# A change to a kernel

A Trainium2 kernel in Tile. Each change is traced through the code before it is run; then its result is given, and at the end why.

## The inputs

From the reference program:

~~~python
D_MODEL = 1024
BATCH = 1
SEQ = 1024
DEPTH = 1
HEAD_DIM = 64
POOL_WINDOWS = (2, 4, 8, 16)
POOL_GROUPS = 4
POOL_GROUP_DIM = D_MODEL // 16
POOL_WIDTH = POOL_GROUPS * POOL_GROUP_DIM
N_Q_HEADS = D_MODEL // 128
N_KV_HEADS = 2
Q_PER_KV = N_Q_HEADS // N_KV_HEADS
WINDOW = 128
ATTN_BLOCK = 128
ATTN_WIDTH = N_Q_HEADS * HEAD_DIM
KV_WIDTH = N_KV_HEADS * HEAD_DIM
CHUNK = 128
SGU_GROUPS = 4
SGU_GROUP_DIM = D_MODEL // 16
SGU_WIDTH = SGU_GROUPS * SGU_GROUP_DIM
N_BRANCHES = 3
IN_COLS = POOL_WIDTH + ATTN_WIDTH + 2 * KV_WIDTH + 2 * SGU_WIDTH + N_BRANCHES * D_MODEL
D_FF = 2816
CONV_WIDTH = 3
ROPE_THETA = 10000.0
EPS = 1e-6
kernel_name = "hybrid_pool_swa_sgu_convffn"
_first_inputs = setup_inputs
_narrow_inputs = setup_inputs
~~~

The reference program's inputs, by name, type and shape:

~~~text
x: float32 [1, 1024, 1024]
positions: int32 [1, 1024]
norm1: float32 [1, 1024]
w_in: float32 [1, 1024, 4608]
q_norm: float32 [1, 64]
k_norm: float32 [1, 64]
sinks: float32 [1, 8]
w_pool: float32 [1, 4, 64, 64]
pool_scale: float32 [1, 256]
sgu_v_norm: float32 [1, 64]
w_s: float32 [1, 4, 128, 128]
b_s: float32 [1, 4, 128]
w_proj_a: float32 [1, 256, 1024]
w_proj_b: float32 [1, 512, 1024]
w_proj_c: float32 [1, 256, 1024]
w_out: float32 [1, 1024, 1024]
norm2: float32 [1, 1024]
w_up: float32 [1, 1024, 5632]
conv_w: float32 [1, 3, 5632]
conv_b: float32 [1, 5632]
w_down: float32 [1, 2816, 1024]
~~~

## The kernel

This version passes the check below. Parts that the changes do not touch are left out, as marked.

~~~python
from contextlib import nullcontext
import concourse.bass as bass
import concourse.tile as tile
from concourse import mybir
F32 = mybir.dt.float32
F32R = mybir.dt.float32r
I32 = mybir.dt.int32
AF = mybir.ActivationFunctionType
ALU = mybir.AluOpType
AX = mybir.AxisListType
P = 128
S = 1024
D = 1024
T = 512
KD = D // P
NT = T // P
D_FF = 2816
NC_FF = D_FF // P
HD = 64
NQ = 8
EPS = 1e-6
NEG = -1.0e30
RT_D = 32.0
MAGIC = 12582912.0
TWO_PI_PARTS = (6.28125, 0.0019340515136718750, 1.2552365660667419e-06, 2.2851054714033646e-11)
PI_F = 3.1415925
C_ID, C_MASK, C_RC, C_FREQ, C_INVW = 0, 128, 384, 416, 448
C_N = 450
HK = KD // 2
KEPT = ("hh", "x", "sm2", "rs", "ss", "ssx", "raw", "w")
N_PRE = 7
def trunk_kernel(tc, x, positions, norm1, w_in, q_norm, k_norm, sinks, w_pool, pool_scale,
                 sgu_v_norm, w_s, b_s, w_proj_a, w_proj_b, w_proj_c, w_out, norm2,
                 w_up, conv_w, conv_b, w_down, cst_d, out, dbg=None, stop=None):
    nc = tc.nc
    act, dve, pe, pool, sp = nc.scalar, nc.vector, nc.tensor, nc.gpsimd, nc.sync
    x, out = x[0], out[0]
    w_in, w_pool, w_s, w_up, w_down = w_in[0], w_pool[0], w_s[0], w_up[0], w_down[0]
    w_proj_a, w_proj_b, w_proj_c, w_out = w_proj_a[0], w_proj_b[0], w_proj_c[0], w_out[0]
    def f(ap):
        return ap.bitcast(F32)
    def dump(name, ap):
        if dbg and name in dbg:
            sp.dma_start(dbg[name], ap)
    dp_cm = tc.tile_pool(name="spill", bufs=1, space=bass.MemoryType.DRAM)
    dp = dp_cm.__enter__()
    kp_cm = tc.tile_pool(name="keep", bufs=1)
    kp = kp_cm.__enter__()
    mp_cm = tc.tile_pool(name="main", bufs=1)
    mp = mp_cm.__enter__()
    psm_cm = tc.tile_pool(name="psm", bufs=1, space=bass.MemoryType.PSUM)
    psm = psm_cm.__enter__()
    uid = [0]
    def slot(tag, bufs, shape, dt, pl=None):
        uid[0] += 1
        return (pl or (kp if tag in KEPT else mp)).tile(shape, dt, tag=tag, name=f"{tag}_{uid[0]}", bufs=bufs)
    def mm_ps(shape=(P, T), dt=F32):
        return slot("mm", 4, list(shape), dt, psm)
    def at_ps(shape=(P, 2, T), dt=F32):
        return slot("at", 2, list(shape), dt, psm)
    def raw(shape):
        return slot("raw", 3, shape, F32)
    def sm2(n=T, dt=F32):
        return slot("sm2", 5, [P, n], dt)
    def t4(shape, dt=F32):
        return slot("t4", 8, shape, dt)
    def split(hi, lo, src):
        split.last = act.activation(hi, src, AF.Copy).ins
        dve.tensor_tensor(lo, src, f(hi), ALU.subtract)
    def split_scaled(hi, lo, src, s):
        act.activation(hi, src, AF.Copy, scale=s)
        dve.scalar_tensor_tensor(lo, src, s, f(hi), ALU.mult, ALU.subtract)
    cA = kp.tile([P, 128 + 16 + 176], F32, name="cA")
    ident = cA[:, 0:128]
    g1c, g2c = cA[:, 128:136], cA[:, 136:144]
    cvc = cA[:, 144:320]
    p1_cm = tc.tile_pool(name="ph1", bufs=1)
    p1 = p1_cm.__enter__()
    cst = p1.tile([P, C_N - 82], F32, name="cst")
    sp.dma_start(ident, cst_d[:, 0:128])
    ck = lambda a, n: cst[:, a - 128 : a - 128 + n]
    mask = ck(C_MASK, 256)
    xs = {}
    def load_x(t):
        xs[t] = [slot("x", 4, [P, D], F32) for _ in range(NT)]
        for i in range(NT):
            r = t * T + i * P
            sp.dma_start(xs[t][i], x[r : r + P, :])
    load_x(0)
    g1row = sm2(P)[0:22, :]
    for dst, src in ((0, norm1), (8, norm2), (16, pool_scale)):
        n = src.shape[1] // P
        sp.dma_start(g1row[dst : dst + n, :], src.rearrange("o (r c) -> (o r) c", c=P))
    sp.dma_start(g1row[18:22, :], b_s[0])
    cB = p1.tile([P, 6 + 8], F32, name="cB")
    pscale, bsc, posf = cB[:, 0:2], cB[:, 2:6], cB[:, 6:14]
    def newton(y, v, z):
        dve.tensor_scalar(y.bitcast(I32), v.bitcast(I32), -0.5, float(0x5F3759DF), ALU.mult, ALU.add)
        for it in range(3):
            dve.tensor_tensor(z, y, y, ALU.mult)
            dve.scalar_tensor_tensor(z, z, -0.5, v, ALU.mult, ALU.mult)
            dve.scalar_tensor_tensor(y, z, 1.5, y, ALU.add, ALU.mult)
    def rsqrt(ss, n, inv, mul=None, y=None):
        w = slot("rs", 4, [P, 3, 16], F32)
        v, y_, z = (w[:, j, 0:n] for j in range(3))
        y = y_ if y is None else y
        dve.tensor_scalar(v, ss, inv, EPS, ALU.mult, ALU.add)
        newton(y, v, z)
        if mul is not None:
            dve.tensor_scalar(y, y, mul, None, ALU.mult)
        return y
    clock = [0.0]
    tasks = []
    def tick():
        again = True
        while again:
            again = False
            for tk in list(tasks):
                if tk[0] <= clock[0] and tk in tasks:
                    step(tk)
                    again = True
    def step(tk):
        try:
            tk[0] = clock[0] + (next(tk[1]) or 0.0)
        except StopIteration:
            tasks.remove(tk)
    def spawn(gen, after=0.0):
        tk = [clock[0] + after, gen]
        tasks.append(tk)
        return tk
    def need(tk):
        while tk in tasks:
            step(tk)
    def three(ps, a, b, first, last, n=T):
        pe.matmul(ps, a(0), b(0), start=first, stop=False)
        pe.matmul(ps, a(0), b(1), start=False, stop=False)
        r = pe.matmul(ps, a(1), b(0), start=False, stop=last)
        clock[0] += 3 * n * 0.216 / 512
        return r
    def transposed(dst, k, srcs, gcol, ps):
        for i in range(NT):
            pe.transpose(ps[:, i * P : (i + 1) * P], srcs[i], ident)
        clock[0] += 0.45
        split_scaled(dst[k][:, 0, :], dst[k][:, 1, :], ps, gcol[:, k : k + 1])
    def sumsq(ss, i, j, src):
        junk = sm2()
        act.activation(junk, src, AF.Square, accum_out=ss[:, 2 * i + j : 2 * i + j + 1])
    def rstd_of(ss, i0, n):
        w = slot("rs", 4, [P, 3, 16], F32)
        v, y, z = (w[:, j, 0:n] for j in range(3))
        sv = ss.rearrange("p (i j) -> p i j", j=2)
        dve.scalar_tensor_tensor(v, sv[:, i0 : i0 + n, 0], D * EPS, sv[:, i0 : i0 + n, 1], ALU.add, ALU.add)
        newton(y, v, z)
        return y
    def norm_x(t, i):
        ss = slot("ss", 3, [P, 16], F32)[:, 0:8]
        sumsq(ss, 0, 0, xs[t][i][:, 0:T])
        if t == 0 and i == NT - 1:
            xh = xs[t][i][:, T:]
            dve.tensor_tensor_reduce(sm2(), xh, xh, 1.0, 0.0, ALU.mult, ALU.add, ss[:, 1:2])
        else:
            sumsq(ss, 0, 1, xs[t][i][:, T:])
        rs = rstd_of(ss, 0, 1)
        return dve.tensor_scalar(xs[t][i], xs[t][i], rs, RT_D, ALU.mult, ALU.mult)
    def new_h():
        return [t[:, k] for t in [slot("hh", 2, [P, HK, 2, T], F32R) for _ in range(2)] for k in range(HK)]
    for i in range(NT):
        normed = norm_x(0, i)
    pa = mm_ps()
    pe.transpose(pa[:, 0:22], g1row, ident[0:22, 0:22])
    act.activation(cA[:, 128:144], pa[:, 0:16], AF.Copy)
    act.activation(cB[:, 0:6], pa[:, 16:22], AF.Copy)
    h = new_h()
    pst = [mm_ps() for _ in range(4)]
# ... lines 175 to 178 left out
    def tok_stream(w, c0, n, nk):
        spk = T // n
        for kb in range(0, nk, 2 * spk):
            rw = raw([P, 2 * spk, n])
            last_raw[0] = sp.dma_start(rw, w[kb * P : (kb + 2 * spk) * P, c0 : c0 + n].rearrange("(k p) c -> p k c", p=P))
            for s2 in range(2):
                wt = slot("wa", 3, [P, 2, spk, n], F32R, p1)
                split(wt[:, 0], wt[:, 1], rw[:, s2 * spk : (s2 + 1) * spk, :])
                yield [(lambda e, wt=wt, q=q: wt[:, e, q, :]) for q in range(spk)]
    class Stream:
        def __init__(self, w, c0, n, nk, behind=None):
            self.gen, self.n, self.nk, self.behind = tok_stream(w, c0, n, nk), n, nk, behind
            self.nxt = None
            self.take()
        def take(self):
            got = self.nxt
            with tc.issue_after(self.behind) if self.behind else nullcontext():
                self.nxt = next(self.gen, None)
            return got
    def tok_major(src, st, evac, ahead=None):
        n, nk = st.n, st.nk
        ps = [mm_ps() for _ in range(NT)]
        k, after = 0, None
        while k < nk:
            wts = st.take()
            if st.nxt is None and ahead:
                after = Stream(*ahead)
            for wt in wts:
                for i in range(NT):
                    three(ps[i][:, 0:n], lambda e: src[k][:, e, i * P : (i + 1) * P], wt, k == 0, k == nk - 1, n)
                k += 1
                if k < nk:
                    tick()
        for i in range(NT):
            evac(i, ps[i][:, 0:n])
        return after
    def w_gran(w, c0):
        rw = raw([P, KD, P])
        sp.dma_start(rw, w[:, c0 : c0 + P].rearrange("(k p) c -> p k c", p=P))
        hi = slot("w", 4, [P, KD, P], F32R)
        lo = slot("w", 4, [P, KD, P], F32R)
        split(hi, lo, rw)
        return (hi, lo)
    def chan_major(ps, wt, src):
        nk = len(src)
        for k in range(nk):
            r = three(ps, lambda e: wt[e][:, k, :], lambda e: src[k][:, e, :], k == 0, k == nk - 1)
            if k == 3:
                tick()
        tick()
        return r
    identr = p1.tile([P, P], F32R, name="identr")
    wpool = p1.tile([P, 2, 2, P], F32R, name="wpool")
    wsT = p1.tile([P, 2, 4, P], F32R, name="wsT")
    kT = p1.tile([P, 4, 5 * P], F32R, name="kT")
    vT = p1.tile([P, 5, 2, 2, HD], F32R, name="vT")
    tabs = p1.tile([P, 2, 2 * NT, 32], F32, name="tabs")
    hist = p1.tile([P, 2, 16], F32, name="hist")
    act.activation(identr, ident, AF.Copy)
    pool.memset(f(kT[:, :, 0:P]), 0.0)
    pool.memset(hist, 0.0)
    gains = p1.tile([P, 3, HD], F32, name="gains")
    sink_t = p1.tile([P, 4 * NQ], F32, name="sink_t")[:, 0:NQ]
    def setup_rope():
        with tc.issue_after(last_raw[0].ins):
            sp.dma_start(cst[:, 0 : C_N - 128], cst_d[:, 128:])
            posi = slot("sm2", 5, [8, P], I32)
            sp.dma_start(posi, positions.rearrange("o (r c) -> (o r) c", c=P))
            for i, src in enumerate((q_norm, k_norm, sgu_v_norm)):
                sp.dma_start(gains[:, i, :], src.partition_broadcast(P).rearrange("p o c -> p (o c)"))
            sp.dma_start(sink_t, sinks.partition_broadcast(P).rearrange("p o c -> p (o c)"))
        posf8 = sm2(P)[0:8, :]
        dve.tensor_copy(posf8, posi)
        pp = at_ps()[:, 0, :]
        pe.transpose(pp[:, 0:8], posf8, ident[0:8, 0:8])
        dve.tensor_copy(posf, pp[:, 0:8])
        rope_tables()
    def setup_rest():
        rowc = sm2(2 * P)
        cw = conv_w[0].rearrange("w (r c) -> (w r) c", c=P)
        cb = conv_b[0].rearrange("(r c) -> r c", c=P)
# ... lines 260 to 286 left out
        cs, sn = (tabs[:, q].rearrange("p b f -> p (b f)") for q in range(2))
# ... lines 288 to 300 left out
    def rope(dst, src, b0, nb, n):
        tmp = t4([P, 1024])[:, 0 : nb * n * HD].rearrange("p (b g d) -> p b g d", b=nb, g=n)
        cs, sn = (tabs[:, q, b0 : b0 + nb, :].unsqueeze(2).to_broadcast([P, nb, n, 32]) for q in range(2))
        for lo in (0, 32):
            dve.tensor_tensor(tmp[:, :, :, lo : lo + 32], src[:, :, :, 32 - lo : 64 - lo], sn, ALU.mult)
            dve.tensor_tensor(dst[:, :, :, lo : lo + 32], src[:, :, :, lo : lo + 32], cs, ALU.mult)
        m = lambda a, lo: a.rearrange("p b g d -> p (b g) d")[:, :, lo : lo + 32]
        dve.tensor_tensor(m(dst, 0), m(dst, 0), m(tmp, 0), ALU.subtract)
        dve.tensor_tensor(m(dst, 32), m(dst, 32), m(tmp, 32), ALU.add)
# ... lines 310 to 363 left out
        parts = (1,) if first else (0, 1)
        st = slot("st", 2, [P, 8, NQ], F32)
# ... lines 366 to 391 left out
        def flip(s):
            pt = at_ps([P, 2, 4, P])
            for c in parts:
                for hh in range(4):
                    pe.transpose(pt[:, c, hh, :], s[:, hh, c * P : (c + 1) * P], ident)
            clock[0] += 0.9
            pair = t4([P, 2, 4, P], F32R), t4([P, 2, 4, P], F32R)
            cs = slice(parts[0], 2)
            split(pair[0][:, cs], pair[1][:, cs], pt[:, cs])
            return pair
# ... lines 402 to 425 left out
        v3 = v.rearrange("p b (g c) -> p (b g) c", c=HD)
# ... lines 427 to 437 left out
        ps = at_ps([P, 4, 256])
# ... lines 439 to 446 left out
        ps = at_ps()
# ... lines 448 to 478 left out
    def h_ahead(t, dst):
        for i in range(NT):
            norm_x(t, i)
            yield 3
    def h_flip(t, dst):
        for k2 in range(0, KD, 2):
            ps = at_ps()
            for q in range(2):
                k = k2 + q
                transposed(dst, k, [xs[t][i][:, k * P : (k + 1) * P] for i in range(NT)], g1c, ps[:, q])
            yield 4
    def norm2_flip(x2, ss, dst, gap, psf, lead):
# ... lines 491 to 493 left out
        for j in range(2):
# ... lines 495 to 500 left out
            for k2 in range(0, 4, 2):
                ps = psf()
                for q in range(2):
                    kk = k2 + q
                    k = 4 * j + kk
                    transposed(dst, k, [xn[i][:, kk * P : (kk + 1) * P] for i in range(NT)], g2c, ps[q])
                    plain = sm2()
                    act.activation(plain, ps[q], AF.Copy, scale=g2c[:, k : k + 1])
                    sp.dma_start(h2d[k // 2][:, k % 2, :], plain)
                yield gap
    def up_raw(o, c):
        rw = raw([P, KD, P])
        c0 = o * D_FF + c * P
        sp.dma_start(rw, w_up[:, c0 : c0 + P].rearrange("(k p) c -> p k c", p=P))
        return rw
    def up_split(src, wt):
        split(wt[:, 0], wt[:, 1], src)
        return wt
    def up_early(c):
        g = up_raw(0, c)
        return {n: up_split(a, slot("w", 4, [P, 2, HK, P], F32R)) for n, a in (("P1", g[:, 0:HK, :]), ("P2", g[:, HK:, :]))}
    def proj_ac(n):
        cols = slice(n * P, n * P + P)
        rw = raw([P, 4, P])
        sp.dma_start(rw[:, 0:2, :], w_proj_a[:, cols].rearrange("(k p) c -> p k c", p=P))
        sp.dma_start(rw[:, 2:4, :], w_proj_c[:, cols].rearrange("(k p) c -> p k c", p=P))
        wp = slot("wp", 2, [P, 2, 4, P], F32R)
        split(wp[:, 0], wp[:, 1], rw)
        return wp
    def proj_b(n):
        cols = slice(n * P, n * P + P)
        rw = raw([P, 4, P])
        for g in range(2):
            sp.dma_start(rw[64 * g : 64 * g + 64, :, :], w_proj_b[256 * g : 256 * g + 256, cols].rearrange("(j d) c -> d j c", d=HD))
        wp = slot("wp", 2, [P, 2, 4, P], F32R)
        split(wp[:, 0], wp[:, 1], rw)
        return wp
    def gated(th, wp, k0, src):
        ps = mm_ps()
        nk = len(src)
        for k in range(nk):
            three(ps, lambda e: wp[:, e, k0 + k, :], src[k], k == 0, k == nk - 1)
        return ps
    x2, sss = [], []
    h2d = [dp.tile([P, 2, T], F32, name=f"h2d{k}") for k in range(4)]
    gd = [dp.tile([P, S], F32, name=f"gd{c}") for c in range(NC_FF)]
    mark = [None]
    spawn(setup_rest(), 24)
    st = Stream(w_in, 768, 256, KD, normed.ins)
    for t in range(2):
        kv = t4([P, NT, 256])
        qs = [t4([P, 2, T]) for _ in range(2)]
        st = tok_major(h, st, lambda i, ps: act.activation(kv[:, i, :], ps, AF.Copy), (w_in, 256, T, KD))
        if t == 0:
            setup_rope()
        kvt = spawn(kv_prep(t, kv))
        tick()
        st = tok_major(h, st, lambda i, ps: act.activation(qs[i // 2][:, i % 2, :], ps, AF.Copy), (w_in, 1024, T, KD))
        need(kvt)
        qa = slot("qa", 1, [P, NT, 1024], F32R)
# ... lines 561 to 568 left out
        def ev(i, ps):
            if i == 0:
                with tc.issue_after(split.last):
                    act.preload_act_table(AF.Gelu_apprx_tanh)
            act.activation(v[:, i, :], ps[:, 256:512], AF.Gelu_apprx_tanh)
            act.activation(u[:, i, :], ps[:, 0:256], AF.Gelu_apprx_tanh)
# ... lines 575 to 577 left out
        side = [spawn(sgu(u, v, sg))]
        tick()
        part = slot("part", 1, [P, KD, T], F32)
        mxs = [lambda q, m=m: m[:, q, :] for m in mx]
        sgs = [lambda q, m=m: m[:, q, :] for m in sg]
        qv = qa.rearrange("p b (e j q) -> p b e j q", e=2, j=4)
        ats = [lambda q, j=j: qv[:, :, q, j, :] for j in range(4)]
        pend = []
        att = []
        merged = []
        def finish_unit():
            kind, n, th, wp = pend.pop(0)
            if kind == 0:
                if n == 0:
                    need(side[1]), need(side[2])
                ps = gated(th, wp, 0, mxs)
                dve.scalar_tensor_tensor(part[:, n, :], th, 1.0, ps, ALU.add, ALU.mult)
            elif kind == 1:
                if n == 0:
                    need(side[0])
                ps = gated(th, wp, 2, sgs)
                dve.scalar_tensor_tensor(th, th, 1.0, ps, ALU.add, ALU.mult)
                dve.tensor_tensor(part[:, n, :], part[:, n, :], th, ALU.add)
            else:
                if n == 0:
# ... lines 603 to 606 left out
                dve.scalar_tensor_tensor(th, th, 1.0, ps, ALU.add, ALU.mult)
                dve.tensor_tensor(th, th, part[:, n, :], ALU.add)
                mg = merged[n]
                act.activation(mg[:, 0, :], th, AF.Copy, scale=0.5)
                mark[0] = dve.scalar_tensor_tensor(mg[:, 1, :], th, 0.5, f(mg[:, 0, :]), ALU.mult, ALU.subtract)
        wp = None
        for i, c0 in enumerate(units):
            if i + 1 < len(units):
                wn = w_gran(w_in, units[i + 1])
            else:
# ... lines 617 to 621 left out
            if i >= 2:
                kind, n = ((i - 2) % 2, (i - 2) // 2) if i < 18 else (2, i - 18)
                if kind != 1:
                    wp = proj_b(n) if kind == 2 else proj_ac(n)
            if i == 20 and t == 0:
                load_x(1)
                spawn(h_ahead(1, None))
            if i == 2:
                for q in qt:
                    need(q)
                for b in range(NT):
                    att.append(spawn(attention(t, b, qa, rqs), 4 + 24 * b))
            ps = mm_ps()
            chan_major(ps, wt, h)
            if i < 2:
                side.append(spawn(pooling(t, i, ps, mx)))
            else:
                th = slot("th", 3, [P, T], F32)
                act.activation(th, ps, AF.Tanh, scale=0.5)
                pend.append((kind, n, th, wp))
                if len(pend) > 1:
                    finish_unit()
            wt = wn
        while pend:
            finish_unit()
        while tasks:
            step(tasks[0])
        ss = slot("ssx", 2, [P, 32], F32)[:, 0:8]
        if t == 0:
            h = new_h()
            spawn(h_flip(1, h), 0.1)
        else:
            h2a = new_h()
            spawn(norm2_flip(x2[0], sss[0], h2a, 5, lambda: [a[:, q] for a in [at_ps()] for q in range(2)], 4))
        if t == 1:
            up0 = [up_early(c) for c in range(2)]
        for nh in range(2):
            def evo(i, ps, nh=nh):
                xh = x2t[i][:, nh * T : (nh + 1) * T]
                dve.tensor_tensor(xh, xh, ps, ALU.add)
                sumsq(ss, i, nh, xh)
                if nh == 1:
                    sp.dma_start(out[(t * NT + i) * P : (t * NT + i + 1) * P, :], x2t[i])
            ahead = (w_out, T, T, KD) if nh == 0 else (w_in, 768, 256, KD) if t == 0 else None
            st = tok_major(merged, st, evo, ahead)
        while tasks:
            step(tasks[0])
        x2.append(x2t)
        sss.append(ss)
    p1_cm.__exit__(None, None, None)
    psm_cm.__exit__(None, None, None)
    mp_cm.__exit__(None, None, None)
    ff_cm = tc.tile_pool(name="ff", bufs=1, reuse_waits="tile")
    ffp = ff_cm.__enter__()
    psb_cm = tc.tile_pool(name="psb", bufs=1, space=bass.MemoryType.PSUM, reuse_waits="tile")
    psb = psb_cm.__enter__()
    def bank():
        return slot("bk", 8, [P, T], F32, psb)
    def q_(shape, dt=F32):
        return slot("q", 13, shape, dt, ffp)
    def h_(shape, dt=F32):
        return slot("hq", 5, shape, dt, ffp)
    h_b22, h_t1, h_t2, h_t3, h_t4 = (h_([P, 2, HK, T], F32R) for _ in range(5))
    def halves(t):
        return lambda e, k: t[:, e, k, :]
    rhs = {"P1": lambda e, k: h2a[k][:, e, :], "P2": lambda e, k: h2a[HK + k][:, e, :], "P3": halves(h_b22),
           "P4": halves(h_t4), "P5": halves(h_t1), "P6": halves(h_t2), "P7": halves(h_t3)}
    def h_second():
        with tc.issue_after(mark[0].ins):
            rs = rstd_of(sss[1], 0, NT)
        for i in range(NT):
            dve.tensor_scalar(x2[1][i], x2[1][i], rs[:, i : i + 1], RT_D, ALU.mult, ALU.mult)
        yield 0.1
        b12, t1 = [], []
        for j in range(2):
            for hh in range(2):
                dst, first = q_([P, 2, T]), q_([P, 2, T])
                sp.dma_start(first, h2d[2 * j + hh])
                for q in range(2):
                    kk = 4 * j + 2 * hh + q
                    ps = bank()
                    for i in range(NT):
                        pe.transpose(ps[:, i * P : (i + 1) * P], x2[1][i][:, kk * P : (kk + 1) * P], ident)
                    clock[0] += 0.45
                    act.activation(dst[:, q, :], ps, AF.Copy, scale=g2c[:, kk : kk + 1])
                yield 0.1
                two = slice(2 * hh, 2 * hh + 2)
                if j == 0:
                    b12.append(dst), t1.append(first)
                    dve.tensor_tensor(first, dst, first, ALU.add)
                    split(h_t1[:, 0, two, :], h_t1[:, 1, two, :], first)
                else:
                    t2, t4 = q_([P, 2, T]), first
                    dve.tensor_tensor(t2, t1[hh], dst, ALU.subtract)
                    split(h_t2[:, 0, two, :], h_t2[:, 1, two, :], t2)
                    dve.tensor_tensor(b12[hh], b12[hh], dst, ALU.subtract)
                    split(h_t3[:, 0, two, :], h_t3[:, 1, two, :], b12[hh])
                    dve.tensor_tensor(t4, t4, t2, ALU.subtract)
                    split(h_t4[:, 0, two, :], h_t4[:, 1, two, :], t4)
                    split(h_b22[:, 0, two, :], h_b22[:, 1, two, :], dst)
                yield 0.1
    pre_d = [dp.tile([P, 2, T], F32, name=f"pre{c}") for c in range(N_PRE)]
    held = {}
    def up_prep(c, ws, names):
        g = up_raw(0, c)
        if names == PRE:
            yield
            for n, a in (("P1", g[:, 0:HK, :]), ("P2", g[:, HK:, :])):
                ws[n] = up_split(a, slot("w", 4, [P, 2, HK, P], F32R))
                yield
            return
        v = up_raw(1, c)
        if names == REST:
            st = held.setdefault(c, {})
            st["s"], st["ug"] = sm2(), q_([P, S])
            sp.dma_start(st["s"], pre_d[c][:, 0, :])
            sp.dma_start(st["ug"][:, 0:T], pre_d[c][:, 1, :])
        a11, a12, a21, a22 = g[:, 0:HK, :], g[:, HK:, :], v[:, 0:HK, :], v[:, HK:, :]
        sa, sb = q_([P, 2, HK, P]), q_([P, 2, HK, P])
        s1, s2, s3, s4 = sa[:, 0], sa[:, 1], sb[:, 0], sb[:, 1]
        yield
        pool.tensor_tensor(s1, a21, a22, ALU.add)
        pool.tensor_tensor(s2, s1, a11, ALU.subtract)
        pool.tensor_tensor(s3, a11, a21, ALU.subtract)
        pool.tensor_tensor(s4, a12, s2, ALU.subtract)
        for n in names:
            wt = slot("w", 4, [P, 2, HK, P], F32R) if n in ("P1", "P6", "P2") else q_([P, 2, HK, P], F32R)
            ws[n] = up_split({"P1": a11, "P2": a12, "P3": s4, "P4": a22, "P5": s1, "P6": s2, "P7": s3}[n], wt)
            yield
    def conv(u, c):
        col = lambda w: cvc[:, w * 44 + c : w * 44 + c + 1]
        y = slot("x", 4, [P, S], F32)
        act.activation(y, u, AF.Identity, bias=col(3), scale=col(2))
        yield y
        for w in (1, 0):
            n = 2 - w
            dve.scalar_tensor_tensor(y[:, n:], u[:, 0 : S - n], col(w), y[:, n:], ALU.mult, ALU.add)
            yield y
    def gate(c, ug, uv):
        for yv in conv(uv, NC_FF + c):
            yield
        for yg in conv(ug, c):
            yield
        act.activation(yg, yg, AF.Silu)
        dve.tensor_tensor(yg, yg, yv, ALU.mult)
        sp.dma_start(gd[c], yg)
    after = [iter(())]
    def up(c, names, ws, prep):
        st = held.setdefault(c, {})
        for n in names:
            start = n in ("P1", "P6", "P5")
            if start:
                st[n] = bank()
            ps = st["P1" if n in ("P1", "P2") else "P6" if n in ("P6", "P7", "P4") else "P5"]
            for k in range(HK):
                pe.matmul(ps, ws[n][:, 0, k, :], rhs[n](0, k), start=start and k == 0, stop=False, skip_group_check=True)
                pe.matmul(ps, ws[n][:, 0, k, :], rhs[n](1, k), start=False, stop=False, skip_group_check=True)
                pe.matmul(ps, ws[n][:, 1, k, :], rhs[n](0, k), start=False, stop=k == HK - 1, skip_group_check=True)
                clock[0] += 0.68
            if n == "P1":
                st["s"] = sm2()
                act.activation(st["s"], ps, AF.Copy)
                if names == PRE:
                    sp.dma_start(pre_d[c][:, 0, :], st["s"])
            elif n == "P2" and names == PRE:
                c11 = sm2()
                act.activation(c11, ps, AF.Copy)
                sp.dma_start(pre_d[c][:, 1, :], c11)
            elif n == "P2":
                st["ug"] = q_([P, S])
                act.activation(st["ug"][:, 0:T], ps, AF.Copy)
            elif n == "P6":
                st["v2"] = sm2()
                dve.tensor_tensor(st["v2"], st["s"], ps, ALU.add)
            elif n == "P7":
                st["v3"] = sm2()
                dve.tensor_tensor(st["v3"], st["s"], ps, ALU.add)
            elif n == "P5":
                st["uv"] = q_([P, S])
                dve.scalar_tensor_tensor(st["uv"][:, T:], st["v3"], -1.0, ps, ALU.mult, ALU.add)
            elif n == "P4":
                dve.tensor_tensor(st["uv"][:, 0:T], st["s"], ps, ALU.add)
            else:
                dve.scalar_tensor_tensor(st["ug"][:, T:], st["v2"], -1.0, ps, ALU.mult, ALU.add)
            tick()
            next(prep, None)
            next(after[0], None)
        if names == PRE:
            held.pop(c)
        else:
            for _ in after[0]:
                pass
            after[0] = gate(c, st["ug"], st["uv"])
            held.pop(c)
    PRE = ("P1", "P2")
    FULL = ("P1", "P6", "P2", "P7", "P5", "P4", "P3")
    REST = ("P6", "P7", "P5", "P4", "P3")
    turns = [(c, PRE) for c in range(N_PRE)] + [(c, REST if c < N_PRE else FULL) for c in range(NC_FF)]
    wss = up0 + [{} for _ in turns[2:]]
    preps = [iter(()) if i < 2 else up_prep(*turns[i][:1], wss[i], turns[i][1]) for i in range(len(turns))]
    spawn(h_second(), 0.1)
    for i, (c, names) in enumerate(turns):
        nxt = preps[i + 1] if i + 1 < len(turns) else iter(())
        next(nxt, None)
        if i == N_PRE:
            while tasks:
                step(tasks[0])
        up(c, names, wss[i], nxt)
        for _ in nxt:
            pass
    A11, A21, A12, A22, B11, B12, B21, B22 = range(8)
    parts = ((0, 6), (6, 11))
    ORDERS = (("P1", "P6", "P2", "P7", "P4", "P3", "P5"), ("P1", "P6", "P2", "P7", "P4", "P5", "P3"))
    raws, sums, ops = {}, {}, {}
    def two(r, a, b):
        return r[:, a : b + 1 : b - a, :]
    def load(q, which):
        e, o = 2 * q, 2 * q + 1
        for x in which:
            if x < B11:
                src = gd[e if x < A12 else o][:, (x % 2) * T : (x % 2) * T + T]
            else:
                f0 = (e if x < B21 else o) * P
                src = w_down[f0 : f0 + P, (x % 2) * T : (x % 2) * T + T]
            sp.dma_start(raws[q][:, x, :], src)
    def fetch(a, b):
        for j, q in enumerate(range(a, b)):
            raws[q] = slot("hh", 2, [P, 8, T], F32) if j in (0, 2) else h_([P, 8, T])
            sums[q] = {}
            load(q, (A11, B11))
        for q in range(a, b):
            load(q, (A21, A22, B12, B22))
        for q in range(a, b):
            load(q, (A12, B21))
    def operands(p, r, st):
        if p == "P1":
            src = two(r, A11, B11)
        elif p == "P6":
            st["1"], st["2"] = q_([P, 2, T]), q_([P, 2, T])
            dve.tensor_tensor(st["1"], two(r, A21, B12), two(r, A22, B11), ALU.add)
            dve.tensor_tensor(st["2"], st["1"], two(r, A11, B22), ALU.subtract)
            src = st["2"]
        elif p == "P2":
            src = two(r, A12, B21)
        elif p == "P7":
            src = q_([P, 2, T])
            dve.tensor_tensor(src, two(r, A11, B12), two(r, A21, B22), ALU.subtract)
        elif p == "P5":
            src = st["1"]
        else:
            j, a = (1, B21) if p == "P4" else (0, A12)
            d4 = q_([P, T])
            dve.tensor_tensor(d4, r[:, a, :], st["2"][:, j, :], ALU.subtract)
            src = (r[:, A22, :], d4) if p == "P4" else (d4, r[:, B22, :])
        hi, lo = slot("w", 4, [P, 2, T], F32R), slot("x", 4, [P, 2, T], F32R)
        if isinstance(src, tuple):
            for j in range(2):
                split(hi[:, j, :], lo[:, j, :], src[j])
        else:
            split(hi, lo, src)
        return hi, lo
    state = {}
    def put(i, dh, fill):
        o = raw([P, T])
        fill(o)
        pool.dma_start(out[i * P : (i + 1) * P, dh * T : (dh + 1) * T], o, accum_op=ALU.add)
    def evacuate(part, p, i, ps):
        if p == "P1" and i == 0:
            state["sv"] = h_([P, 8, T])
            state["v3"] = [sm2() for _ in range(NT)]
        s, v2, v3 = state["sv"][:, i, :], state["sv"][:, NT + i, :], state["v3"][i]
        c22 = lambda o: dve.scalar_tensor_tensor(o, v3, -1.0, ps, ALU.mult, ALU.add)
        c12 = lambda o: dve.scalar_tensor_tensor(o, v2, -1.0, ps, ALU.mult, ALU.add)
        last = p == ORDERS[part][-1]
        if p == "P1":
            act.activation(s, ps, AF.Copy)
        elif p == "P2":
            put(i, 0, lambda o: act.activation(o, ps, AF.Copy))
        elif p in ("P6", "P7"):
            dve.tensor_tensor(v2 if p == "P6" else v3, s, ps, ALU.add)
        elif p == "P4":
            put(NT + i, 0, lambda o: dve.tensor_tensor(o, s, ps, ALU.add))
        elif p == "P3" and not last:
            dve.tensor_tensor(v3, v3, ps, ALU.add)
        else:
            if last:
                put(i, 1, c12)
            if p == "P5":
                put(NT + i, 1, c22)
    todo = [(part, p, q) for part, (a, b) in enumerate(parts) for p in ORDERS[part] for q in range(a, b)]
    ahead = 3
    fetch(*parts[0])
    for _ in after[0]:
        pass
    for j in range(ahead):
        _, p, q = todo[j]
        ops[todo[j]] = operands(p, raws[q], sums[q])
    sets = {}
    for j, (part, p, q) in enumerate(todo):
        a, b = parts[part]
        start = q == a and p in ("P1", "P6", ORDERS[part][-2])
        if start:
            sets[p] = [bank() for _ in range(NT)]
        ps = sets["P1" if p in ("P1", "P2") else "P6" if p in ("P6", "P7", "P4") else ORDERS[part][-2]]
        if j + ahead < len(todo):
            pn, n, qn = todo[j + ahead]
            ops[todo[j + ahead]] = operands(n, raws[qn], sums[qn])
        hi, lo = ops.pop((part, p, q))
        for i in range(NT):
            ts = slice(i * P, (i + 1) * P)
            pe.matmul(ps[i], hi[:, 0, ts], hi[:, 1, :], start=start, stop=False, skip_group_check=True)
            pe.matmul(ps[i], hi[:, 0, ts], lo[:, 1, :], start=False, stop=False, skip_group_check=True)
            pe.matmul(ps[i], lo[:, 0, ts], hi[:, 1, :], start=False, stop=q == b - 1, skip_group_check=True)
            if q == b - 1:
                evacuate(part, p, i, ps[i])
        if p == "P3" and q == a and part + 1 < len(parts):
            fetch(*parts[part + 1])
    ff_cm.__exit__(None, None, None)
    kp_cm.__exit__(None, None, None)
    psb_cm.__exit__(None, None, None)
    dp_cm.__exit__(None, None, None)
_INS = ['x', 'positions', 'norm1', 'w_in', 'q_norm', 'k_norm', 'sinks', 'w_pool', 'pool_scale',
        'sgu_v_norm', 'w_s', 'b_s', 'w_proj_a', 'w_proj_b', 'w_proj_c', 'w_out', 'norm2',
        'w_up', 'conv_w', 'conv_b', 'w_down']
_OUTS = [((1, S, D), 'float32')]
def _constants():
    import numpy as np
    c = np.zeros((P, C_N), np.float32)
    c[:, C_ID : C_ID + P] = np.eye(P, dtype=np.float32)
    i, j = np.arange(P)[:, None], np.arange(P)[None, :]
    c[:, C_MASK : C_MASK + P] = np.where(j > i, 0.0, NEG)
    c[:, C_MASK + P : C_MASK + 2 * P] = np.where(j <= i, 0.0, NEG)
    t = np.arange(16)
    for jt in range(2):
        for half in range(2):
# ... lines 957 to 962 left out
def kernel(**inputs):
    import numpy as _np
    import concourse.bacc as _bacc
    from concourse.bass_utils import run_bass_kernel_spmd as _run
    nc = _bacc.Bacc("TRN2", target_bir_lowering=False, num_devices=1, dynamic_dma_scratch_size=1024)
    arrays, args = {}, []
    ins = {n: _np.ascontiguousarray(inputs[n]) for n in _INS}
    ins["cst"] = _constants()
    for name, a in ins.items():
        arrays[f"in_{name}_dram"] = a
        args.append(nc.dram_tensor(f"in_{name}_dram", a.shape, mybir.dt.from_np(a.dtype), kind="ExternalInput").ap())
    for i, (shape, dtype) in enumerate(_OUTS):
        dt = mybir.dt.from_np(_np.dtype(dtype))
        args.append(nc.dram_tensor(f"out_{i}_dram", shape, dt, kind="ExternalOutput").ap())
    with tile.TileContext(nc, schedule_with_timeline_sim=True) as tc:
        trunk_kernel(tc, *args)
    r = _run(nc, [arrays], core_ids=[0])
    return r.results[0]["out_0_dram"]
~~~

## The check

Each version is built for the chip and then run in the instruction-level simulator with its race detector on. The run must end, and the outputs must be finite and agree with the reference within bounds. A version can fail by a data race, a semaphore race, a deadlock, NaN or inf, wrong values, a read of memory that it has not written, or a refusal by the build. The simulator fills memory that was never written with NaN and refuses most reads of bytes that still belong to an earlier tile. Tile gives a tile its slot at its first write; tiles of one tag take their slots in the order in which the code first writes them, while other ready work may be reordered; a deadlock over slots is found when the kernel is built.

## Change 1, to the kernel above

~~~diff
--- before.py
+++ after.py
@@ -29,6 +29,8 @@
 HK = KD // 2
 KEPT = ("hh", "x", "sm2", "rs", "ss", "ssx", "raw", "w")
 N_PRE = 7
+PRE_SETS = ((0, 1), (2, 3), (4, 5, 6))
+LOADS, READY = 9, 7
 def trunk_kernel(tc, x, positions, norm1, w_in, q_norm, k_norm, sinks, w_pool, pool_scale,
                  sgu_v_norm, w_s, b_s, w_proj_a, w_proj_b, w_proj_c, w_out, norm2,
                  w_up, conv_w, conv_b, w_down, cst_d, out, dbg=None, stop=None):
@@ -722,7 +724,8 @@
                 yield 0.1
     pre_d = [dp.tile([P, 2, T], F32, name=f"pre{c}") for c in range(N_PRE)]
     held = {}
-    def up_prep(c, ws, names):
+    def up_prep(c, names):
+        ws = wss[c, names]
         g = up_raw(0, c)
         if names == PRE:
             yield
@@ -765,73 +768,94 @@
         act.activation(yg, yg, AF.Silu)
         dve.tensor_tensor(yg, yg, yv, ALU.mult)
         sp.dma_start(gd[c], yg)
-    after = [iter(())]
-    def up(c, names, ws, prep):
-        st = held.setdefault(c, {})
-        for n in names:
-            start = n in ("P1", "P6", "P5")
-            if start:
-                st[n] = bank()
-            ps = st["P1" if n in ("P1", "P2") else "P6" if n in ("P6", "P7", "P4") else "P5"]
-            for k in range(HK):
-                pe.matmul(ps, ws[n][:, 0, k, :], rhs[n](0, k), start=start and k == 0, stop=False, skip_group_check=True)
-                pe.matmul(ps, ws[n][:, 0, k, :], rhs[n](1, k), start=False, stop=False, skip_group_check=True)
-                pe.matmul(ps, ws[n][:, 1, k, :], rhs[n](0, k), start=False, stop=k == HK - 1, skip_group_check=True)
-                clock[0] += 0.68
-            if n == "P1":
-                st["s"] = sm2()
-                act.activation(st["s"], ps, AF.Copy)
-                if names == PRE:
-                    sp.dma_start(pre_d[c][:, 0, :], st["s"])
-            elif n == "P2" and names == PRE:
-                c11 = sm2()
-                act.activation(c11, ps, AF.Copy)
-                sp.dma_start(pre_d[c][:, 1, :], c11)
-            elif n == "P2":
-                st["ug"] = q_([P, S])
-                act.activation(st["ug"][:, 0:T], ps, AF.Copy)
-            elif n == "P6":
-                st["v2"] = sm2()
-                dve.tensor_tensor(st["v2"], st["s"], ps, ALU.add)
-            elif n == "P7":
-                st["v3"] = sm2()
-                dve.tensor_tensor(st["v3"], st["s"], ps, ALU.add)
-            elif n == "P5":
-                st["uv"] = q_([P, S])
-                dve.scalar_tensor_tensor(st["uv"][:, T:], st["v3"], -1.0, ps, ALU.mult, ALU.add)
-            elif n == "P4":
-                dve.tensor_tensor(st["uv"][:, 0:T], st["s"], ps, ALU.add)
-            else:
-                dve.scalar_tensor_tensor(st["ug"][:, T:], st["v2"], -1.0, ps, ALU.mult, ALU.add)
-            tick()
-            next(prep, None)
-            next(after[0], None)
-        if names == PRE:
+    gates = []
+    def up(c, names, n):
+        st, ws = held.setdefault(c, {}), wss[c, names]
+        start = n in ("P1", "P6", "P5")
+        if start:
+            st[n] = bank()
+        ps = st["P1" if n in ("P1", "P2") else "P6" if n in ("P6", "P7", "P4") else "P5"]
+        for k in range(HK):
+            pe.matmul(ps, ws[n][:, 0, k, :], rhs[n](0, k), start=start and k == 0, stop=False, skip_group_check=True)
+            pe.matmul(ps, ws[n][:, 0, k, :], rhs[n](1, k), start=False, stop=False, skip_group_check=True)
+            pe.matmul(ps, ws[n][:, 1, k, :], rhs[n](0, k), start=False, stop=k == HK - 1, skip_group_check=True)
+            clock[0] += 0.68
+        if n == "P1":
+            st["s"] = sm2()
+            act.activation(st["s"], ps, AF.Copy)
+            if names == PRE:
+                sp.dma_start(pre_d[c][:, 0, :], st["s"])
+        elif n == "P2" and names == PRE:
+            c11 = sm2()
+            act.activation(c11, ps, AF.Copy)
+            sp.dma_start(pre_d[c][:, 1, :], c11)
+        elif n == "P2":
+            st["ug"] = q_([P, S])
+            act.activation(st["ug"][:, 0:T], ps, AF.Copy)
+        elif n == "P6":
+            st["v2"] = sm2()
+            dve.tensor_tensor(st["v2"], st["s"], ps, ALU.add)
+        elif n == "P7":
+            st["v3"] = sm2()
+            dve.tensor_tensor(st["v3"], st["s"], ps, ALU.add)
+            if names == REST:
+                c22(st, st["P5"])
+        elif n == "P5":
+            if names == FULL:
+                c22(st, ps)
+        elif n == "P4":
+            dve.tensor_tensor(st["uv"][:, 0:T], st["s"], ps, ALU.add)
+        else:
+            dve.scalar_tensor_tensor(st["ug"][:, T:], st["v2"], -1.0, ps, ALU.mult, ALU.add)
+        tick()
+        if gates and next(gates[0], 0) == 0:
+            gates.pop(0)
+        if n == names[-1]:
             held.pop(c)
-        else:
-            for _ in after[0]:
-                pass
-            after[0] = gate(c, st["ug"], st["uv"])
-            held.pop(c)
+            if names != PRE:
+                gates.append(gate(c, st["ug"], st["uv"]))
+    def c22(st, ps):
+        st["uv"] = q_([P, S])
+        dve.scalar_tensor_tensor(st["uv"][:, T:], st["v3"], -1.0, ps, ALU.mult, ALU.add)
     PRE = ("P1", "P2")
     FULL = ("P1", "P6", "P2", "P7", "P5", "P4", "P3")
-    REST = ("P6", "P7", "P5", "P4", "P3")
-    turns = [(c, PRE) for c in range(N_PRE)] + [(c, REST if c < N_PRE else FULL) for c in range(NC_FF)]
-    wss = up0 + [{} for _ in turns[2:]]
-    preps = [iter(()) if i < 2 else up_prep(*turns[i][:1], wss[i], turns[i][1]) for i in range(len(turns))]
+    REST = ("P6", "P5", "P7", "P4", "P3")
+    turns = [(c, n, PRE) for cs in PRE_SETS for n in PRE for c in cs]
+    full, rest = list(range(N_PRE, NC_FF)), list(range(N_PRE))
+    while full:
+        late = [(rest[0], n, REST) for n in REST] if rest and len(full) <= 2 * len(rest) else []
+        line = [(full[0], n, FULL) for n in FULL]
+        if late:
+            rest.pop(0)
+        turns += late[:3] + line[:1] + late[3:] + line[1:]
+        full.pop(0)
+    wss = {(c, names): {} for c, _, names in turns}
+    for c, ws in enumerate(up0):
+        wss[c, PRE] = ws
+    preps = {key: iter(()) if wss[key] else up_prep(*key) for key in wss}
+    begun = set()
+    def begin(j):
+        c, _, names = turns[min(j, len(turns) - 1)]
+        if (c, names) not in begun:
+            begun.add((c, names))
+            next(preps[c, names], None)
     spawn(h_second(), 0.1)
-    for i, (c, names) in enumerate(turns):
-        nxt = preps[i + 1] if i + 1 < len(turns) else iter(())
-        next(nxt, None)
-        if i == N_PRE:
+    filled = 0
+    for j, (c, n, names) in enumerate(turns):
+        if n == FULL[0] and names == FULL and tasks:
             while tasks:
                 step(tasks[0])
-        up(c, names, wss[i], nxt)
-        for _ in nxt:
-            pass
+        begin(j + LOADS)
+        while filled < min(j + READY, len(turns)):
+            cc, nn, names2 = turns[filled]
+            begin(filled)
+            while nn not in wss[cc, names2]:
+                next(preps[cc, names2])
+            filled += 1
+        up(c, names, n)
     A11, A21, A12, A22, B11, B12, B21, B22 = range(8)
     parts = ((0, 6), (6, 11))
-    ORDERS = (("P1", "P6", "P2", "P7", "P4", "P3", "P5"), ("P1", "P6", "P2", "P7", "P4", "P5", "P3"))
+    ORDERS = (("P1", "P2", "P6", "P7", "P4", "P3", "P5"), ("P1", "P2", "P6", "P7", "P4", "P5", "P3"))
     raws, sums, ops = {}, {}, {}
     def two(r, a, b):
         return r[:, a : b + 1 : b - a, :]
@@ -848,71 +872,83 @@
         for j, q in enumerate(range(a, b)):
             raws[q] = slot("hh", 2, [P, 8, T], F32) if j in (0, 2) else h_([P, 8, T])
             sums[q] = {}
-            load(q, (A11, B11))
+            load(q, (A11, B11, A12, B21))
         for q in range(a, b):
-            load(q, (A21, A22, B12, B22))
-        for q in range(a, b):
-            load(q, (A12, B21))
+            load(q, (A21, B12, A22, B22))
+    def presum(r, st):
+        st["1"], st["2"] = q_([P, 2, T]), q_([P, 2, T])
+        dve.tensor_tensor(st["1"], two(r, A21, B12), two(r, A22, B11), ALU.add)
+        dve.tensor_tensor(st["2"], st["1"], two(r, A11, B22), ALU.subtract)
     def operands(p, r, st):
         if p == "P1":
             src = two(r, A11, B11)
         elif p == "P6":
-            st["1"], st["2"] = q_([P, 2, T]), q_([P, 2, T])
-            dve.tensor_tensor(st["1"], two(r, A21, B12), two(r, A22, B11), ALU.add)
-            dve.tensor_tensor(st["2"], st["1"], two(r, A11, B22), ALU.subtract)
             src = st["2"]
         elif p == "P2":
             src = two(r, A12, B21)
         elif p == "P7":
-            src = q_([P, 2, T])
-            dve.tensor_tensor(src, two(r, A11, B12), two(r, A21, B22), ALU.subtract)
+            src = two(r, A11, B12)
+            dve.tensor_tensor(src, src, two(r, A21, B22), ALU.subtract)
         elif p == "P5":
             src = st["1"]
+        elif p == "P4":
+            d4 = two(r, A12, B21)
+            dve.tensor_tensor(d4, d4, st["2"], ALU.subtract)
+            src = two(r, A22, B21)
         else:
-            j, a = (1, B21) if p == "P4" else (0, A12)
-            d4 = q_([P, T])
-            dve.tensor_tensor(d4, r[:, a, :], st["2"][:, j, :], ALU.subtract)
-            src = (r[:, A22, :], d4) if p == "P4" else (d4, r[:, B22, :])
+            src = two(r, A12, B22)
         hi, lo = slot("w", 4, [P, 2, T], F32R), slot("x", 4, [P, 2, T], F32R)
-        if isinstance(src, tuple):
-            for j in range(2):
-                split(hi[:, j, :], lo[:, j, :], src[j])
-        else:
-            split(hi, lo, src)
+        split(hi, lo, src)
         return hi, lo
     state = {}
-    def put(i, dh, fill):
-        o = raw([P, T])
-        fill(o)
+    def add(i, dh, o):
         pool.dma_start(out[i * P : (i + 1) * P, dh * T : (dh + 1) * T], o, accum_op=ALU.add)
     def evacuate(part, p, i, ps):
         if p == "P1" and i == 0:
             state["sv"] = h_([P, 8, T])
             state["v3"] = [sm2() for _ in range(NT)]
         s, v2, v3 = state["sv"][:, i, :], state["sv"][:, NT + i, :], state["v3"][i]
-        c22 = lambda o: dve.scalar_tensor_tensor(o, v3, -1.0, ps, ALU.mult, ALU.add)
-        c12 = lambda o: dve.scalar_tensor_tensor(o, v2, -1.0, ps, ALU.mult, ALU.add)
-        last = p == ORDERS[part][-1]
+        over = lambda v: dve.scalar_tensor_tensor(v, v, -1.0, ps, ALU.mult, ALU.add)
         if p == "P1":
             act.activation(s, ps, AF.Copy)
         elif p == "P2":
-            put(i, 0, lambda o: act.activation(o, ps, AF.Copy))
+            o = raw([P, T])
+            act.activation(o, ps, AF.Copy)
+            add(i, 0, o)
         elif p in ("P6", "P7"):
             dve.tensor_tensor(v2 if p == "P6" else v3, s, ps, ALU.add)
         elif p == "P4":
-            put(NT + i, 0, lambda o: dve.tensor_tensor(o, s, ps, ALU.add))
-        elif p == "P3" and not last:
-            dve.tensor_tensor(v3, v3, ps, ALU.add)
+            dve.tensor_tensor(s, s, ps, ALU.add)
+            add(NT + i, 0, s)
+        elif part + 1 < len(parts):
+            if p == "P3":
+                dve.tensor_tensor(v3, v3, ps, ALU.add)
+            else:
+                for ti, v in ((i, v2), (NT + i, v3)):
+                    over(v)
+                    add(ti, 1, v)
+        elif p == "P5":
+            over(v3)
+            add(NT + i, 1, v3)
+            o = state["o"][:, i, :]
+            dve.tensor_tensor(o, o, v2, ALU.subtract)
         else:
-            if last:
-                put(i, 1, c12)
-            if p == "P5":
-                put(NT + i, 1, c22)
+            o = state["o"][:, i, :]
+            dve.tensor_tensor(o, o, ps, ALU.add)
+            sp.dma_start(out[i * P : (i + 1) * P, T:], o)
+    def olds():
+        state["o"] = h_([P, NT, T])
+        for i in range(NT):
+            sp.dma_start(state["o"][:, i, :], out[i * P : (i + 1) * P, T:])
     todo = [(part, p, q) for part, (a, b) in enumerate(parts) for p in ORDERS[part] for q in range(a, b)]
     ahead = 3
+    for g in gates[:-1]:
+        for _ in g:
+            pass
     fetch(*parts[0])
-    for _ in after[0]:
-        pass
+    for g in gates[-1:]:
+        for _ in g:
+            pass
     for j in range(ahead):
         _, p, q = todo[j]
         ops[todo[j]] = operands(p, raws[q], sums[q])
@@ -923,6 +959,10 @@
         if start:
             sets[p] = [bank() for _ in range(NT)]
         ps = sets["P1" if p in ("P1", "P2") else "P6" if p in ("P6", "P7", "P4") else ORDERS[part][-2]]
+        if p == "P2":
+            presum(raws[q], sums[q])
+        if p == "P4" and q == a and part + 1 == len(parts):
+            olds()
         if j + ahead < len(todo):
             pn, n, qn = todo[j + ahead]
             ops[todo[j + ahead]] = operands(n, raws[qn], sums[qn])
~~~

### Trace

1. Hunks in order.
 - Constants `PRE_SETS`, `LOADS`, `READY`.
 - `up_prep(c, names)` now looks up `wss`.
 - `up` does one product per call; `gates` becomes a list; `c22` takes tag q. `REST` becomes P6, P5, P7, P4, P3.
 - `turns` interleaves REST and FULL work, touching tags raw 3, w 4, q 13, sm2 5, bk 8.
 - Down phase: `ORDERS` puts P2 second, load order changes, and `presum` takes two q tiles. P7, P4 and P3 operands are formed in place in `raws`.
 - Evacuation adds from `sv` and `v3` directly. `olds` takes one hq tile and reads `out`; the drain of gates is split around `fetch`.

2. Turn list. PRE gives turns 0..13: c0P1 c1P1 c0P2 c1P2, c2P1 c3P1 c2P2 c3P2, c4P1 c5P1 c6P1 c4P2 c5P2 c6P2. `full` has 15 entries and `rest` 7. 15 <= 14 fails, so 7 goes alone. 14 <= 14 holds, so 0 pairs with 8; then 9 is alone and 1 pairs with 10. The last pair is 6 with 20, and 21 runs alone with `rest` empty. Every c appears once complete.

3. Are weights present at each product? `while nn not in wss[cc, names2]: next(preps[cc, names2])` runs to turn j+6. The generator emits in `names` order, and `turns` keeps that order for each key. `up0` dicts are installed before `preps`, so c0 and c1 get empty iterators. No StopIteration arises.

4. Raw order in PRE. At j=0 `begin(9)` starts c5 before c2 and c3, so raw's order is c5, c2, c3, c6, c4. Could c5 starve the pool? c6 takes the slot c2 frees after its P2 split, and c4 takes the one c3 frees. The w order is c2P1 c3P1 c2P2 c3P2 c4P1 c5P1 c6P1 c4P2. The last four fit the four slots, and c5P2 then needs only the c4P1 matmul. No cycle.

5. `h_second` against early use. It steps once per `tick()`, since each step leaves the time 0.1 past the clock. Its ten steps end by j=9, and turn 14 drains any remainder. P6 reads `h_t2` first at turn 15. Its q tiles number at most 4 kept plus 3 working, beside `sa`, `sb` of c7 from j=8. That is under 13.

6. A steady period of 19 turns: n at 0..6, r P6 P5 P7 at 7..9, f P1 at 10, r P4 P3 at 11, 12, f at 13..18.
 sm2 lifetimes: `s_r` is loaded at -2 while the previous f holds `s` and `v2` (3 live). Then come s_n, v2_n, v3_n (4 live). At 9 `s_r`, `v2_r`, `v3_r` are live; at 10 `s_r`, `v2_r`, `s_f`. The maximum is 4 of 5.

7. Raw in that period: g_r, v_r are issued at -2 and g_f, v_f at 1. v_f needs g_r freed, which the pool sums of r do; v_r is freed by the P4 split. The pool sums do not wait for v_f. The w order P6_r, P1_f, P6_f, P2_f follows the matmul order.

8. q in that period. At j=9: r's P7, P4, P3, `ug_r`, `uv_r`; f's `sa`, `sb`, P7. That is 8, plus 2 for n's gate and perhaps 2 for the previous f's, 12 in all, or 13 in the last period, where the previous r's `ug` is still held. At j=16: P5, P4, P3 of f, `sa`, `sb`, P7 of the next n, `ug_f`, `uv_f`, and r's two, 10 in all, plus what older gates still hold. Gates lag, as 19 calls face 21 steps per period. Could that lock? A gate reads only `ug`, `uv`, `cvc` and x tiles, none depending on a later q tile, so it is ready work that frees its own slots.

9. REST values. P7 runs `c22(st, st["P5"])`: the P5 bank holds only P5 because P3 comes later, so uv[T:] = P5 - v3. P4 then writes `st["uv"][:, 0:T]`, after that tile exists. P3 adds to the P5 bank and ug[T:] = P5 + P3 - v2, as before. The first matmul of each bank has `start`; live banks for r and f are P6, P5, P1, well below 8, and no two open groups share one.

10. Gates. `next(gates[0], 0) == 0` is false for the yielded None and true at exhaustion. The last gate appended is c=21. `gates[:-1]` is drained before `fetch(0, 6)`, which reads gd[0..11]. gd[21] is read only by q=10 in the second fetch. No read precedes its write.

11. Presum. In part 0, P2 is j 6..11 and P6 is 12..17. `presum(q0)` is at j=6 and P6 q0's operands at j=9, so `st["2"]` exists three trips early; q5 is at 11 against 14. In part 1, P2 starts at 47 and P6 at 52, the same distance. Six chunks use 12 of 13 q slots. Part 0's last P5 operands come at j=38, before part 1's first presum.

12. In-place operands. P7: `r[:, 0:6:5]` minus `r[:, 1:8:6]` overwrites A11 and B12; P1 and presum have read them. P4: `r[:, 2:7:4]` minus `st["2"]` overwrites A12 and B21 after P2's split. Its source is `r[:, 3:7:3]`, A22 and the new B21. P3 takes `r[:, 2:8:5]`, the new A12 and B22. P4 precedes P3 in both orders, and P5 uses `st["1"]`, untouched. These match the old operands.

13. Evacuation. In part 0 the P3 set gives v3 += P3, then P5 gives v2 = P3+P5-v2 and v3 = P5-v3. In part 1, P5 gives v3 = P5-v3 and o -= v2, then P3 gives o += P5+P3. Old `c12` and `c22` agree. `s` is overwritten at P4, after P7's last read of it. Each DVE instruction has at most one PSUM input, and the writes go to SBUF.

14. hq slots. Part 0: q1, q3, q4, q5, `sv` = 5. The part 1 fetch at j=30 takes three; q4's P3 split is emitted later, yet waits only for w and x slots freed by matmuls. Then q7, q9, q10, new `sv`, `o` = 5, the old `sv` freed once its adds land.

15. `out` order. `olds` reads rows 0..511, columns T: on SP after the accumulates of part 0 issued from GpSimd. The Trainium skill's DMA page orders such a pair only by the completion semaphore. Tile generates that from tracked accesses; the passing code's plain write to `out` followed by an accumulate already needs such an edge. Part 1's other adds go to other rows or columns. The final store reads `o`, which depends on the load.

16. Weighing: indices, values, banks and slot counts all close. The left-out attention parts are not altered. The riskiest new access is the `olds` read of `out` behind the accumulating DMAs, closed by the tracked dependence between `add(ti, 1, v)` and `sp.dma_start(state["o"][:, i, :], out[...])`. The next risk is a slot lock on q, at up to 13 of 13, where gates can always run. The forecast is that the version passes.

Verdict before the run: it passes the check (chance of passing: 80 in 100).

### Result

The version passed the check. It also gave the right result on a Trainium2 chip.

## Why change 1 passed

A near version produced NaN or inf:

~~~text
NonfiniteError: gd6_240 has 65536 nan elements, 100%
~~~

From that version to this one:

~~~diff
--- before.py
+++ after.py
@@ -824,5 +824,5 @@
     full, rest = list(range(N_PRE, NC_FF)), list(range(N_PRE))
     while full:
-        late = [(rest[0], n, REST) for n in REST] if rest and len(full) <= 2 * len(rest) - 1 else []
+        late = [(rest[0], n, REST) for n in REST] if rest and len(full) <= 2 * len(rest) else []
         line = [(full[0], n, FULL) for n in FULL]
         if late:
@@ -943,6 +943,9 @@
     todo = [(part, p, q) for part, (a, b) in enumerate(parts) for p in ORDERS[part] for q in range(a, b)]
     ahead = 3
+    for g in gates[:-1]:
+        for _ in g:
+            pass
     fetch(*parts[0])
-    for g in gates:
+    for g in gates[-1:]:
         for _ in g:
             pass
~~~

The interleaving is where the change could most easily have broken. `gates` is a queue, and each `up` call advances only `gates[0]` by one step. One `gate` takes seven steps, so a 19-call period meets 21 steps of work and the queue grows.

Counted by hand, after c=21's last product the queue holds the gates of 6, 20 and 21, none begun. `fetch(*parts[0])` loads q 0 to 5, which reads `gd[0]` to `gd[11]`, so `gd[6]` must be written first. The loop over `gates[:-1]` issues gates 6 and 20 before that fetch. Only gate 21 comes after it, and `gd[21]` is read only by q=10, in the second fetch.

The near version drained every gate after the fetch. There the last pair was 6 with 21, and the queue ended as 20, 6, 21. Its loads of `gd[6]` were issued ahead of `sp.dma_start(gd[c], yg)` for c=6, with no earlier write to wait on. The message names `gd6_240`, all NaN, which fits the rule in the check that unwritten memory holds NaN.

By the same count, the new pairing condition alone would leave gate 6 pending too (not run); the drain is what protects. The old kernel ran every REST turn before the FULL turns and kept a single pending gate, c=21.

The trace in hindsight. The forecast was right. Step 10 decided it: "`gates[:-1]` is drained before `fetch(0, 6)`, which reads gd[0..11]", with c=21 last. Step 8 counted the lag, "19 calls face 21 steps per period", but neither step carried it to the end, where gates 6, 20 and 21 wait and gd[6] depends on the drain. Step 16 therefore ranked the `olds` read as riskiest, while the near version broke at gd6. Two side claims are false, both harmless. Step 5 says that `h_second` steps once per `tick()`; `step` reads `clock[0]` before `next` runs, and a step with transposes adds 0.9 to the clock, so `tick` takes the following step as well and the ten steps end at j=5. Step 11 calls part 1 "the same distance"; with five chunks `presum` is at 47 and the P6 operands at 49, two trips early and not three. The pass settles the doubts over slot locks on q, raw, w and hq in the build, and the order of `olds` behind the accumulating DMAs in the simulator; the separate chip run gave the right result. Steps 15 and 16 leaned on Tile tracking accesses to `out`.

To carry over. When deferred writers become a queue advanced a step per call, count the backlog at the last call, and check that each pending writer is issued before the fetch that reads its buffer.
